# A change to a kernel

A Trainium2 kernel in Tile. Each change is traced through the code before it is run; then its result is given, and at the end why.

## The inputs

From the reference program:

~~~python
D_MODEL = 1024
BATCH = 1
SEQ = 256
DEPTH = 2
D_FF = 2816
EPS = 1e-6
Q_BLOCK = 128
NEG_INF = -1e30
MLA_HEADS = 8
MLA_NOPE_DIM = 64
MLA_ROPE_DIM = 32
MLA_V_DIM = 64
MLA_Q_RANK = 256
MLA_KV_RANK = 128
ROPE_BASE = 10000.0
DIFF_HEADS = 8
DIFF_HEAD_DIM = 32
POOL_WINDOWS = (2, 4, 8, 16)
POOL_GROUP = 128
POOL_WIDTH = POOL_GROUP * len(POOL_WINDOWS)
N_BRANCH = 3
BRANCH_WIDTH = 512
DIFF_QK = DIFF_HEADS * 2 * DIFF_HEAD_DIM
DIFF_V = DIFF_HEADS * 2 * DIFF_HEAD_DIM
GATE_WIDTH = N_BRANCH * D_MODEL
IN_SPLITS = (MLA_Q_RANK, MLA_KV_RANK, MLA_ROPE_DIM, DIFF_QK, DIFF_QK, DIFF_V, POOL_WIDTH, GATE_WIDTH)
IN_WIDTH = sum(IN_SPLITS)
kernel_name = "hybrid_mla_diffattn_pool_macaron"
~~~

The reference program's inputs, by name, type and shape:

~~~text
x: float32 [1, 256, 1024]
positions: int32 [1, 256]
ffn1_norm: float32 [2, 1024]
ffn1_w_gate: float32 [2, 1024, 2816]
ffn1_w_up: float32 [2, 1024, 2816]
ffn1_w_down: float32 [2, 2816, 1024]
mix_norm: float32 [2, 1024]
w_in: float32 [2, 1024, 5536]
mla_q_norm: float32 [2, 256]
mla_w_uq: float32 [2, 256, 768]
mla_kv_norm: float32 [2, 128]
mla_w_ukv: float32 [2, 128, 1024]
diff_lambda_q1: float32 [2, 32]
diff_lambda_k1: float32 [2, 32]
diff_lambda_q2: float32 [2, 32]
diff_lambda_k2: float32 [2, 32]
diff_subln: float32 [2, 64]
pool_w: float32 [2, 4, 128, 128]
pool_b: float32 [2, 4, 128]
pool_scale: float32 [2, 512]
w_branch: float32 [2, 3, 512, 1024]
w_out: float32 [2, 1024, 1024]
ffn2_norm: float32 [2, 1024]
ffn2_w_gate: float32 [2, 1024, 2816]
ffn2_w_up: float32 [2, 1024, 2816]
ffn2_w_down: float32 [2, 2816, 1024]
final_norm: float32 [1024]
~~~

## The kernel

This version passes the check below. Parts that the changes do not touch are left out, as marked.

~~~python
import math
from contextlib import ExitStack
import numpy as np
import concourse.bass as bass
import concourse.tile as tile
from concourse import mybir
from concourse.masks import make_identity
from concourse._compat import with_exitstack
F32 = mybir.dt.float32
F32R = mybir.dt.float32r
I32 = mybir.dt.int32
BF16 = mybir.dt.bfloat16
AF = mybir.ActivationFunctionType
ALU = mybir.AluOpType
AX = mybir.AxisListType
P = 128
D = 1024
S = 256
DEPTH = 2
DFF = 2816
EPS = 1e-6
KD = D // P
KF = DFF // P
NH = 8
ROPE_HALF = 16
MLA_SCALE = 96.0 ** -0.5
DIFF_SCALE = 32.0 ** -0.5
NEG = -1e30
def sevens(layer, pre):
    return (2048,) if (layer, pre) == (0, "ffn1") else (1024, 2048)
C_CQ, C_DQ, C_DK, C_DV, C_P, C_G = 0, 416, 928, 1440, 1952, 2464
SM_F1, SM_MX, SM_F2, SM_QN, SM_KVN, SM_SUB, SM_PB, SM_PS, SM_N = 0, 8, 16, 24, 26, 27, 28, 32, 36
SM_INV = SM_N * DEPTH
SM_RC = SM_INV + ROPE_HALF
SM_DS = SM_RC + 64
SM_SL = SM_DS + 4
SM_W = SM_SL + NH
def plan():
    tiles = []
    def add(name, layer, k, nk, c, nc_):
        tiles.append((name, layer, k, nk, c, nc_))
    def ffn(layer, pre):
        for c in range(0, 2 * DFF, 1024):
            blocks = range(c, min(c + 1024, 2 * DFF), 512)
            order = [(b, k) for k in (0, 4) for b in blocks] if c == 0 else [(b, k) for b in blocks for k in (0, 4)]
            if c // 2 in sevens(layer, pre):
                order = [(c, 0), (c + 512, 0), (c + 512, 4), (c, 4)]
            for b, k in order:
                add(f"{pre}_gu", layer, k, 4, b, 512)
        for half in range(2):
            for k in range(0, KF, 4):
                add(f"{pre}_w_down", layer, k, min(4, KF - k), half * 512, 512)
    for l in range(DEPTH):
        ffn(l, "ffn1")
        for c, n in ((C_CQ, 416), (C_P, 512), (C_DQ, 512)):
            for k in (0, 4):
                add("w_in", l, k, 4, c, n)
        add("mla_w_uq", l, 0, 2, 0, 768)
        add("ukv", l, 0, 1, 0, 1024)
        for c in (C_DK, C_DV):
            for k in (0, 4):
                add("w_in", l, k, 4, c, 512)
        add("pool", l, 0, 4, 0, 128)
        for half in range(2):
            for i in range(3):
                for k in (0, 4):
                    add("w_in", l, k, 4, C_G + i * D + half * 512, 512)
        for half in range(2):
            for i in (2, 0, 1):
                add(f"w_branch{i}", l, 0, 4, half * 512, 512)
        for half in range(2):
            for k in (0, 4):
                add("w_out", l, k, 4, half * 512, 512)
        ffn(l, "ffn2")
    return tiles
@with_exitstack
def trunk(ctx, tc, x, xt, positions, wall, small, lamrow, fnorm, out):
    nc = tc.nc
    offs, off = {}, 0
# ... lines 80 to 82 left out
    const = ctx.enter_context(tc.tile_pool(name="const", bufs=1))
    wp = ctx.enter_context(tc.tile_pool(name="wp", bufs=3))
    s8 = ctx.enter_context(tc.tile_pool(name="s8", bufs=1))
    tp = ctx.enter_context(tc.tile_pool(name="tp", bufs=2))
    sp = ctx.enter_context(tc.tile_pool(name="sp", bufs=4))
    pa = ctx.enter_context(tc.tile_pool(name="pa", bufs=4, space=bass.MemoryType.PSUM))
    pt = ctx.enter_context(tc.tile_pool(name="pt", bufs=3, space=bass.MemoryType.PSUM))
    po = ctx.enter_context(tc.tile_pool(name="po", bufs=1, space=bass.MemoryType.PSUM))
    def acc():
        return pa.tile([P, 512], F32, tag="acc", name="acc")
    def trp():
        return pt.tile([P, 512], F32, tag="tr", name="tr")
    def big(shape, dt, name):
        return s8.tile(shape, dt, tag="s8", name=name, bufs=7)
    def big2(shape, dt, name):
        return s8.tile(shape, dt, tag="y", name=name, bufs=3)
    h = const.tile([P, 2, D], F32, name="h")
    ident = const.tile([P, P], F32, name="ident")
    sm = const.tile([P, SM_W], F32, name="sm")
    mhalf = const.tile([P, 16], F32, name="mhalf")
    nc.scalar.dma_start(out=sm, in_=small)
    xT = s8.tile([P, KD, S], F32, tag="s8", name="xT", bufs=7)
    idle = const.tile([P, 256], BF16, name="idle")
    nc.vector.memset(idle, 0.0)
    ps_idle = trp()
    def idling(n):
        for i in range(n):
            nc.tensor.matmul(ps_idle[:, :256], lhsT=idle[:, :P], rhs=idle, start=True, stop=True)
    idling(24)
    make_identity(nc, ident)
    nc.vector.memset(mhalf, -0.5)
    def col(l, at, n=1):
        return sm[:, l * SM_N + at:l * SM_N + at + n]
    def wsrc(spec):
        _, _, _, nk, _, n = spec
        return wall[offs[spec]:offs[spec] + P * nk * n].rearrange("(p k n) -> p k n", p=P, k=nk)
    RAWS = 5
    latest = [None]
    def wraw(spec):
        latest[0] = spec
        raw = wp.tile([P, spec[3], spec[5]], F32, tag="raw", name="raw", bufs=RAWS)
        nc.sync.dma_start(out=raw, in_=wsrc(spec))
        return raw
    opening = []
    order_of = {t: i for i, t in enumerate(plan())}
    pending_splits = {}
    def wsplit(spec):
        if spec not in pending_splits:
            pending_splits[spec] = wsplit_now(spec)
        return pending_splits.pop(spec)
    def ahead():
        i = order_of[latest[0]] + 1
        if i < len(order_of):
            spec = plan()[i]
            pending_splits[spec] = wsplit_now(spec)
    def wsplit_now(spec):
        latest[0] = spec
        _, _, _, nk, _, n = spec
        raw = wp.tile([P, nk, n], F32, tag="raw", name="raw", bufs=RAWS)
        hi = wp.tile([P, nk, n], F32R, tag="hi", name="hi")
        lo = wp.tile([P, nk, n], F32R, tag="lo", name="lo")
        first = offs[spec] < 6 * P * 2048
        fl = lambda a: a.rearrange("p k n -> p (k n)")
        rawf, hif, lof = fl(raw), fl(hi), fl(lo)
        def split(ks):
            nc.scalar.copy(out=hif[:, ks], in_=rawf[:, ks])
            nc.vector.tensor_tensor(out=lof[:, ks], in0=rawf[:, ks], in1=hif[:, ks].bitcast(F32), op=ALU.subtract)
        if first:
            for k in range(nk):
                nc.sync.dma_start(out=raw[:, k], in_=wsrc(spec)[:, k])
                split(slice(k * n, (k + 1) * n))
                if opening:
                    opening.pop(0)()
            return hi, lo
        nc.sync.dma_start(out=raw, in_=wsrc(spec))
        step = nk * n // (1 if spec[0].startswith("ffn") else 2)
        for k in range(0, nk * n, step):
            split(slice(k, k + step))
        return hi, lo
    def mm3(ps, lh, ll, rh, rl, start, stop):
        nc.tensor.matmul(ps, lhsT=lh, rhs=rh, start=start, stop=False)
        nc.tensor.matmul(ps, lhsT=lh, rhs=rl, start=False, stop=False)
        nc.tensor.matmul(ps, lhsT=ll, rhs=rh, start=False, stop=stop)
    flat = lambda a: a.rearrange("p k n -> p (k n)")
    def parts(x):
        hi = wp.tile([P, 4, 512], F32R, tag="hi", name="hi")
        lo = wp.tile([P, 4, 512], F32R, tag="lo", name="lo")
        nc.scalar.copy(out=flat(hi), in_=flat(x))
        nc.vector.tensor_tensor(out=flat(lo), in0=flat(x), in1=flat(hi).bitcast(F32), op=ALU.subtract)
        return hi, lo
    class Seven:
        def __init__(self, xh, xl):
            self.xh, self.xl = xh, xl
            self.sh = None
        def stream(self, uh, ul):
            uf = big2([P, KD, S], F32, "uf")
            f = lambda a: a.rearrange("p k s -> p (k s)")
            nc.vector.tensor_tensor(out=f(uf), in0=f(uh).bitcast(F32), in1=f(ul).bitcast(F32), op=ALU.add)
            sf = big2([P, 4, 4, P], F32, "sf")
            a = lambda i, j: uf[:, 4 * j:4 * j + 4, i * P:(i + 1) * P]
            for dst, x, y, op in ((0, a(1, 0), a(1, 1), ALU.add), (1, sf[:, 0], a(0, 0), ALU.subtract),
                                  (2, a(0, 0), a(1, 0), ALU.subtract), (3, a(0, 1), sf[:, 1], ALU.subtract)):
                nc.vector.tensor_tensor(out=sf[:, dst], in0=x, in1=y, op=op)
            self.sh = big([P, 4, 4, P], F32R, "sh")
            self.sl = big([P, 4, 4, P], F32R, "sl")
            g = lambda x: x.rearrange("p s k q -> p (s k q)")
            nc.scalar.copy(out=g(self.sh), in_=g(sf))
            nc.vector.tensor_tensor(out=g(self.sl), in0=g(sf), in1=g(self.sh).bitcast(F32), op=ALU.subtract)
        def sums(self, specs):
            s11, s12, s22, self.s21 = specs
            self.b12, self.b11, self.b22 = wraw(s12), wraw(s11), wraw(s22)
            self.t1 = big2([P, 4, 512], F32, "t1")
            self.t2 = big([P, 4, 512], F32, "t2")
            sub = lambda o, x, y: nc.vector.tensor_tensor(out=flat(o), in0=flat(x), in1=flat(y), op=ALU.subtract)
            sub(self.t1, self.b12, self.b11)
            sub(self.t2, self.b22, self.t1)
            sub(self.b12, self.b22, self.b12)
            self.p1 = parts(self.b11)
        def more(self):
            self.b21 = wraw(self.s21)
            self.p5 = parts(self.t1)
        def product(self, ps, s, w, onto=False):
            for k in range(4):
                if isinstance(s, tuple):
                    tk = slice(s[0] * P, (s[0] + 1) * P)
                    xh, xl = self.xh(4 * s[1] + k)[:, tk], self.xl(4 * s[1] + k)[:, tk]
                else:
                    xh, xl = self.sh[:, s, k], self.sl[:, s, k]
                wh, wl = w[0][:, k, :], w[1][:, k, :]
                for n, (x, y) in enumerate(((xh, wh), (xh, wl), (xl, wh))):
                    nc.tensor.matmul(ps, lhsT=x, rhs=y, start=not onto and k == 0 and n == 0, stop=k == 3 and n == 2,
                                     skip_group_check=onto)
        def run(self, between):
            add = lambda o, x, y: nc.vector.tensor_tensor(out=o, in0=x, in1=y, op=ALU.add)
            tile_ = lambda name: tp.tile([P, 512], F32, tag="U", name=name, bufs=4)
            a = acc()
            self.product(a, (0, 0), self.p1)
            m1 = tile_("m1")
            nc.scalar.copy(out=m1, in_=a)
            p6 = parts(self.t2)
            d = acc()
            self.product(d, 0, self.p5)
            m5 = tile_("m5")
            nc.scalar.copy(out=m5, in_=d)
            nc.vector.tensor_tensor(out=flat(self.t1), in0=flat(self.b21), in1=flat(self.t2), op=ALU.subtract)
            between()
            p7 = parts(self.b12)
            b = acc()
            self.product(b, 1, p6)
            p2 = parts(self.b21)
            add(m1, b, m1)
            c = acc()
            self.product(c, 2, p7)
            p3 = parts(self.b22)
            u3 = tile_("u3")
            add(u3, c, m1)
            self.product(a, (0, 1), p2, True)
            p4 = parts(self.t1)
            add(m5, u3, m5)
            self.product(d, 3, p3, True)
            self.product(c, (1, 1), p4, True)
            ahead()
            c12 = tile_("c12")
            add(c12, d, m1)
            add(m1, c, m1)
            return (a, c12), (m1, m5)
    def gemm_tokens(specs, xh, xl, n, before=None, tail=1, early=None):
        ps = [acc(), acc()]
        last = specs[-1][2] + specs[-1][3] - 1
        parts = [[s] for s in specs[:-tail]] + [specs[-tail:]]
        for part in parts:
            w = [(s[2] + j, hi[:, j, :], lo[:, j, :]) for s in part for hi, lo in (wsplit(s),) for j in range(s[3])]
            if before and part is parts[-1]:
                before()
            if early and part is parts[0]:
                early()
            order = [(k, wh, wl, t) for k, wh, wl in w for t in range(2)]
            if part is parts[-1]:
                order.sort(key=lambda o: o[3])
            for k, wh, wl, t in order:
                tk = slice(t * P, (t + 1) * P)
                mm3(ps[t][:, :n], xh(k)[:, tk], xl(k)[:, tk], wh, wl, k == 0, k == last)
        return ps
    def rsqrt_mean(dst, src, n):
        nc.vector.tensor_scalar(out=dst, in0=src, scalar1=1.0 / n, scalar2=EPS, op0=ALU.mult, op1=ALU.add)
        nc.gpsimd.tensor_tensor(out=dst, in0=dst, in1=mhalf[:, :dst.shape[1]], op=ALU.pow)
    class Norm:
        def __init__(self, l, at):
            self.l, self.at = l, at
            self.hi = big([P, KD, S], F32R, "uhi")
            self.lo = big([P, KD, S], F32R, "ulo")
            self.ss = sp.tile([P, 2, 2], F32, tag="ss", name="ss", bufs=2)
        def half(self, n):
            for j in range(2):
                ps = trp()
                for i in range(2):
                    k = n * 4 + j * 2 + i
                    for t in range(2):
                        nc.tensor.transpose(
                            out=ps[:, (i * 2 + t) * P:(i * 2 + t + 1) * P],
                            in_=h[:, t, k * P:(k + 1) * P], identity=ident)
                for i in range(2):
                    k = n * 4 + j * 2 + i
                    g = col(self.l, self.at + k)
                    src = ps[:, i * S:(i + 1) * S]
                    nc.scalar.activation(out=self.hi[:, k, :], in_=src, func=AF.Identity, scale=g)
                    nc.vector.scalar_tensor_tensor(
                        out=self.lo[:, k, :], in0=src, scalar=g, in1=self.hi[:, k, :].bitcast(F32),
                        op0=ALU.mult, op1=ALU.subtract)
            self.squares(n)
        def first(self, k):
            g = col(self.l, self.at + k)
            nc.sync.dma_start(out=xT[:, k, :], in_=xt[k * P:(k + 1) * P])
            nc.vector.tensor_scalar(out=self.hi[:, k, :], in0=xT[:, k, :], scalar1=g, scalar2=None, op0=ALU.mult)
            nc.vector.scalar_tensor_tensor(out=self.lo[:, k, :], in0=xT[:, k, :], scalar=g,
                                           in1=self.hi[:, k, :].bitcast(F32), op0=ALU.mult, op1=ALU.subtract)
        def squares(self, n):
            for t in range(2):
                sq = tp.tile([P, 512], F32, tag="C", name="sq")
                nc.scalar.activation(out=sq, in_=h[:, t, n * 512:(n + 1) * 512], func=AF.Square,
                                     accum_out=self.ss[:, n, t:t + 1])
        def factor(self):
            self.r = sp.tile([P, 2], F32, tag="r", name="r", bufs=2)
            nc.vector.tensor_tensor(out=self.r, in0=self.ss[:, 0, :], in1=self.ss[:, 1, :], op=ALU.add)
            rsqrt_mean(self.r, self.r, D)
        def row(self):
            dg = tp.tile([P, 2, P], F32, tag="C", name="dg")
            for t in range(2):
                nc.vector.tensor_scalar(out=dg[:, t, :], in0=ident, scalar1=self.r[:, t:t + 1], scalar2=None, op0=ALU.mult)
            prb = trp()
            nc.tensor.matmul(prb[:, :S], lhsT=ones, rhs=dg.rearrange("p t q -> p (t q)"), start=True, stop=True)
            rb = tp.tile([P, S], F32, tag="rb", name="rb", bufs=1)
            nc.vector.tensor_copy(out=rb, in_=prb[:, :S])
            return rb
        def xh(self, k):
            return self.hi[:, k, :]
        def xl(self, k):
            return self.lo[:, k, :]
    def split_evac(hi, lo, src, scale=None):
        if scale is None:
            nc.scalar.copy(out=hi, in_=src)
            nc.vector.tensor_tensor(out=lo, in0=src, in1=hi.bitcast(F32), op=ALU.subtract)
        else:
            nc.scalar.activation(out=hi, in_=src, func=AF.Identity, scale=scale)
            nc.vector.scalar_tensor_tensor(out=lo, in0=src, scalar=scale, in1=hi.bitcast(F32),
                                           op0=ALU.mult, op1=ALU.subtract)
    def ffn(l, pre, u, following, midway=None):
        ghi, glo = [], []
        opened = bool(opening)
        def turned(c, g):
            for j in range(0, g[0].shape[1] // P, 2):
                ptr = trp()
                for i in range(2):
                    for t in range(2):
                        nc.tensor.transpose(out=ptr[:, (i * 2 + t) * P:(i * 2 + t + 1) * P],
                                            in_=g[t][:, (j + i) * P:(j + i + 1) * P], identity=ident)
                k = c // P + j
                if k % 8 == 0:
                    ghi.append(big([P, 8, S], F32R, "ghi"))
                    glo.append(big2([P, 8, S], F32R, "glo"))
                split_evac(ghi[k // 8][:, k % 8:k % 8 + 2, :].rearrange("p k s -> p (k s)"),
                           glo[k // 8][:, k % 8:k % 8 + 2, :].rearrange("p k s -> p (k s)"), ptr)
        pending = None
        for c in range(0, DFF, 512):
            n = min(512, DFF - c)
            if c == 1024 and midway:
                midway(g[0][:, :2])
            spec = lambda b, k: (f"{pre}_gu", l, k, 4, b, 512)
            if c == 0:
                ps = [[b() for _ in range(2)] for b in (acc, trp)]
                for k0 in (0, 4):
                    for m in range(2):
                        wh, wl = wsplit(spec(m * 512, k0))
                        for k in range(4):
                            for t in range(2):
                                tk = slice(t * P, (t + 1) * P)
                                mm3(ps[m][t], u.xh(k0 + k)[:, tk], u.xl(k0 + k)[:, tk], wh[:, k, :], wl[:, k, :],
                                    k0 + k == 0, k0 + k == KD - 1)
                if opened:
                    u.squares(0)
                    u.squares(1)
                u.factor()
                seven = Seven(u.xh, u.xl)
                if sevens(l, pre)[0] == 1024:
                    seven.stream(u.hi, u.lo)
            elif c in sevens(l, pre):
                rows = seven.run(lambda: turned(*pending))
                ps = [[rows[t][m] for t in range(2)] for m in range(2)]
            elif n == 512:
                ps = []
                for m in range(2):
                    ps.append(gemm_tokens([spec(2 * c + m * 512, k) for k in (0, 4)], u.xh, u.xl, 512))
                    if m == 0:
                        turned(*pending)
                        if c == 512 and not seven.sh:
                            seven.stream(u.hi, u.lo)
                    elif c + 512 in sevens(l, pre):
                        at = 2 * c + 1024
                        seven.sums([spec(at, 0), spec(at + 512, 0), spec(at + 512, 4), spec(at, 4)])
            else:
                both = gemm_tokens([spec(2 * c, k) for k in (0, 4)], u.xh, u.xl, 512, lambda: turned(*pending))
                ps = [[b[:, m * n:(m + 1) * n] for b in both] for m in range(2)]
            if c + 512 in sevens(l, pre):
                seven.more()
            elif c not in sevens(l, pre):
                ahead()
            g = []
            for t in range(2):
                r = u.r[:, t:t + 1]
                sg = tp.tile([P, n], F32, tag="B", name="sg")
                nc.scalar.activation(out=sg, in_=ps[0][t], func=AF.Silu, scale=r)
                gt = tp.tile([P, n], F32, tag="A", name="g", bufs=4)
                nc.vector.scalar_tensor_tensor(out=gt, in0=ps[1][t], scalar=r, in1=sg, op0=ALU.mult, op1=ALU.mult)
                g.append(gt)
            pending = c, g
        nxt = following() if following else None
        for half in range(2):
            pd = gemm_tokens([(f"{pre}_w_down", l, k, min(4, KF - k), half * 512, 512) for k in range(0, KF, 4)],
                             lambda k: ghi[k // 8][:, k % 8, :], lambda k: glo[k // 8][:, k % 8, :], 512,
                             tail=1 if nxt else 2, early=(lambda: turned(*pending)) if half == 0 else None)
            for t in range(2):
                hs = h[:, t, half * 512:(half + 1) * 512]
                nc.vector.scalar_tensor_tensor(out=hs, in0=pd[t], scalar=0.5, in1=hs, op0=ALU.mult, op1=ALU.add)
            if nxt:
                nxt.half(half)
            elif l == DEPTH - 1 and pre == "ffn2":
                last_half(half)
        return nxt
    cosk = const.tile([P, 2, ROPE_HALF], F32, name="cosk")
    sink = const.tile([P, 2, ROPE_HALF], F32, name="sink")
    cosq = const.tile([P, 2, ROPE_HALF], F32, name="cosq")
    sinq = const.tile([P, 2, ROPE_HALF], F32, name="sinq")
    mask = const.tile([P, S], F32, name="mask")
    ndist = const.tile([P, 2, S], F32, name="ndist")
    neglam = const.tile([P, DEPTH], F32, name="neglam")
    subc = const.tile([P, DEPTH], F32, name="subc")
    groups = [(0, range(p, NH, 2), P) for p in range(2)]
    groups += [(1, range(p + 4 * j, p + 4 * j + 4, 2), S) for j in range(2) for p in range(2)]
    def tables(after):
        pi = sp.tile([P, 2], I32, tag="pi", name="pi", bufs=1)
        pr = tp.tile([P, S], I32, tag="C", name="pr")
        nc.gpsimd.tensor_copy(out=pi, in_=after.bitcast(I32))
        nc.gpsimd.tensor_copy(out=pr[:, :2], in_=after.bitcast(I32))
        nc.scalar.dma_start(out=pi, in_=positions.rearrange("b (t p) -> (b p) t", p=P))
        nc.scalar.dma_start(out=pr, in_=positions.broadcast_to([P, S]))
        part = big([P, 2, 2, S], F32, "part")
        ci = sp.tile([P, 2, 2], I32, tag="ci", name="ci", bufs=1)
        cf = sp.tile([P, 2, 2], F32, tag="cf", name="cf", bufs=1)
        ri = tp.tile([P, 2, S], I32, tag="C", name="ri")
        rf = tp.tile([P, 2, S], F32, tag="B", name="rf")
# ... lines 433 to 449 left out
        pf = sp.tile([P, 2], F32, tag="pf", name="pf", bufs=1)
        nc.vector.tensor_copy(out=pf, in_=pi)
        ang = sp.tile([P, 2, ROPE_HALF], F32, tag="ang", name="ang", bufs=1)
        kk = sp.tile([P, 2, ROPE_HALF], F32, tag="kk", name="kk", bufs=1)
# ... lines 454 to 460 left out
        for bits in (5, 13, 21, 40):
            c = math.floor(rest * 2.0 ** bits) / 2.0 ** bits if bits < 40 else rest
            rest -= c
            nc.vector.scalar_tensor_tensor(out=ang, in0=kk, scalar=-c, in1=ang, op0=ALU.mult, op1=ALU.add)
# ... lines 465 to 472 left out
        lr = tp.tile([P, DEPTH, 4, 32], F32, tag="C", name="lr")
        nc.scalar.dma_start(out=lr.rearrange("p l f d -> p (l f d)"), in_=lamrow.broadcast_to([P, DEPTH * P]))
        lpr = tp.tile([P, DEPTH, 2, 32], F32, tag="C", name="lpr")
        nc.vector.tensor_tensor(out=lpr, in0=lr[:, :, 0::2, :], in1=lr[:, :, 1::2, :], op=ALU.mult)
        le = sp.tile([P, DEPTH, 2], F32, tag="le", name="le", bufs=1)
# ... lines 478 to 484 left out
    def rope(eng, dst1, dst2, x1, x2, cos, sin, shape, out_shape=None):
        tmp = [sp.tile(shape, F32, tag="rt", name="rt", bufs=4) for _ in range(4)]
        eng.tensor_tensor(out=tmp[0], in0=x1, in1=cos, op=ALU.mult)
        eng.tensor_tensor(out=tmp[1], in0=x2, in1=sin, op=ALU.mult)
        eng.tensor_tensor(out=tmp[2], in0=x2, in1=cos, op=ALU.mult)
        eng.tensor_tensor(out=tmp[3], in0=x1, in1=sin, op=ALU.mult)
        b = [t.broadcast_to(out_shape) if out_shape else t for t in tmp]
        eng.tensor_tensor(out=dst1, in0=b[0], in1=b[1], op=ALU.subtract)
        eng.tensor_tensor(out=dst2, in0=b[2], in1=b[3], op=ALU.add)
    def mixing(l, u, following):
        wi = lambda c, n: [("w_in", l, k, 4, c, n) for k in (0, 4)]
        ps = gemm_tokens(wi(C_CQ, 416), u.xh, u.xl, 416)
        u.factor()
        rb = u.row()
        sq2 = sp.tile([P, 2, 2], F32, tag="sq2", name="sq2", bufs=2)
        r2 = sp.tile([P, 2], F32, tag="r2", name="r2", bufs=2)
        nc.vector.tensor_tensor(out=r2, in0=u.r, in1=u.r, op=ALU.mult)
        for t in range(2):
            for i, (a, b) in enumerate(((0, 256), (256, 384))):
                sq = tp.tile([P, 512], F32, tag="C", name="sq")
# ... lines 505 to 512 left out
        for t in range(2):
            nc.vector.tensor_scalar(out=sq2[:, t, :], in0=sq2[:, t, :], scalar1=u.r[:, t:t + 1], scalar2=None, op0=ALU.mult)
            c = tp.tile([P, 512], F32, tag="B", name="c")
            nc.vector.tensor_scalar(out=c[:, :256], in0=ps[t][:, :256], scalar1=sq2[:, t, 0:1], scalar2=None, op0=ALU.mult)
            nc.vector.tensor_scalar(out=c[:, 256:384], in0=ps[t][:, 256:384], scalar1=sq2[:, t, 1:2], scalar2=None, op0=ALU.mult)
            kr = sp.tile([P, 32], F32, tag="kr", name="kr", bufs=2)
# ... lines 519 to 522 left out
        cTh = tp.tile([P, 3, S], F32R, tag="cTh", name="cTh", bufs=1)
        cTl = tp.tile([P, 3, S], F32R, tag="cTl", name="cTl", bufs=1)
# ... lines 525 to 532 left out
        def gemm_dims(c, evac):
            w = [wsplit(spec) for spec in wi(c, 512)]
            for j in range(2):
                ps = acc()
                for i in range(2):
                    m = j * 2 + i
                    for k in range(KD):
                        wh, wl = w[k // 4]
                        mm3(ps[:, i * S:(i + 1) * S], wh[:, k % 4, m * P:(m + 1) * P], wl[:, k % 4, m * P:(m + 1) * P],
                            u.xh(k), u.xl(k), k == 0, k == KD - 1)
                evac(j, ps.rearrange("p (i s) -> p i s", i=2))
        def scaled(dst, const_):
            def evac(j, ps):
                for i in range(2):
                    nc.vector.scalar_tensor_tensor(out=dst[:, j * 2 + i, :], in0=ps[:, i, :], scalar=const_(j * 2 + i), in1=rb,
                                                   op0=ALU.mult, op1=ALU.mult)
            return evac
        yT = {}
        gemm_dims(C_P, scaled(pT, lambda j: 1.0))
        for j in range(2):
            ptr = trp()
# ... lines 554 to 557 left out
            for i in range(2):
                src = ptr[:, i * S:(i + 1) * S]
                if j * 2 + i < 3:
                    split_evac(cTh[:, j * 2 + i, :], cTl[:, j * 2 + i, :], src, col(l, SM_QN + j * 2 + i))
                else:
                    for e, copy in enumerate((nc.scalar.copy, nc.vector.tensor_copy)):
                        copy(out=k8[64:96, 4 * e:4 * e + 4, :],
                             in_=src[64:96].rearrange("p (o s) -> p o s", o=1).broadcast_to([32, 4, S]))
        gemm_dims(C_DQ, scaled(dqT, lambda j: sm[:, SM_DS + j:SM_DS + j + 1]))
        qns = []
        uqh, uql = wsplit(("mla_w_uq", l, 0, 2, 0, 768))
        for t in range(2):
            cb = cosq[:, t:t + 1, :].broadcast_to([P, 4, 16])
            sb = sinq[:, t:t + 1, :].broadcast_to([P, 4, 16])
            for j in range(2):
                ps = acc()
                for k in range(2):
                    tk, cs_ = slice(t * P, (t + 1) * P), slice(j * 384, (j + 1) * 384)
                    mm3(ps[:, :384], cTh[:, k, tk], cTl[:, k, tk], uqh[:, k, cs_], uql[:, k, cs_], k == 0, k == 1)
                psv = ps[:, :384].rearrange("p (h d) -> p h d", d=96)
                qn = tp.tile([P, 4, 96], F32, tag="qn", name="qn", bufs=4)
                qns.append((t, j, qn))
                qr = sp.tile([P, 4, 32], F32, tag="qr", name="qr", bufs=2)
# ... lines 581 to 584 left out
        for j in range(4):
            ps = acc()
            for i in range(2):
                m = j * 2 + i
                cs_ = slice(m * 64, (m + 1) * 64)
                mm3(ps[:64, i * S:(i + 1) * S], kvh[:, 0, cs_], kvl[:, 0, cs_], cTh[:, 2, :], cTl[:, 2, :], True, True)
            nc.vector.tensor_copy(out=kT[:64, 2 * j:2 * j + 2, :].rearrange("p i s -> p (i s)"), in_=ps[:64])
        for t in range(2):
            ps = acc()
            tk = slice(t * P, (t + 1) * P)
            mm3(ps, cTh[:, 2, tk], cTl[:, 2, tk], kvh[:, 0, 512:], kvl[:, 0, 512:], True, True)
            nc.scalar.copy(out=v8[:, 0, t, :], in_=ps)
        for t, j, qn in qns:
# ... lines 598 to 602 left out
        def scores_mla(g):
            qt, hds, nk = groups[g]
            ps = trp()
            for i, hd in enumerate(hds):
                nc.tensor.matmul(ps[:, i * nk:(i + 1) * nk], lhsT=qT[:, hd, qt * P:(qt + 1) * P], rhs=kT[:, hd, :nk],
                                 start=True, stop=True)
            return ps
        def scores_diff(g):
            qt, hds, nk = groups[g]
            ps = [trp(), trp()]
            for i, hd in enumerate(hds):
                for m in range(2):
                    a = ((hd % 2) * 2 + m) * 32
                    nc.tensor.matmul(ps[m][:, i * nk:(i + 1) * nk], lhsT=dqT[a:a + 32, hd // 2, qt * P:(qt + 1) * P],
                                     rhs=dkT[a:a + 32, hd // 2, :nk], start=True, stop=True)
            return ps
        def softmax(g, ps, bias, sums, slope):
            qt, hds, nk = groups[g]
            nh = len(hds)
            e = tp.tile([P, 512], F32, tag="A", name="e", bufs=4)
            mx = sp.tile([P, 4], F32, tag="mx", name="mx")
# ... lines 624 to 630 left out
            for i, hd in enumerate(hds):
                sl = slice(i * nk, (i + 1) * nk)
                nc.scalar.activation(out=e[:, sl], in_=e[:, sl], func=AF.Exp, bias=mx[:, i:i + 1],
                                     scale=-(2.0 ** -(hd + 1)) if slope else -1.0, accum_out=sums[:, i:i + 1])
            return e
        def attend(g, e, v, o):
            qt, hds, nk = groups[g]
# ... lines 638 to 640 left out
            eT = tp.tile([P, 512], F32, tag="C", name="eT")
# ... lines 642 to 648 left out
        def heads(ap):
            return ap.rearrange("p (h d) -> p h d", h=NH)
        def over64(ap):
            return ap.rearrange("p (h o) -> p h o", o=1).broadcast_to([P, NH, 64])
        def finish(branch, qt, o1, scale):
            y = yT[branch]
            ptr = trp()
            for j in range(4):
                nc.tensor.transpose(out=ptr[:, j * P:(j + 1) * P], in_=o1[:, j * P:(j + 1) * P], identity=ident)
            split_evac(y[:, 0, :, qt * P:(qt + 1) * P], y[:, 1, :, qt * P:(qt + 1) * P],
                       ptr.rearrange("p (j q) -> p j q", j=4), scale)
        def normalised(o, sums):
            rs = sp.tile([P, NH], F32, tag="rs", name="rs")
            nc.vector.reciprocal(out=rs, in_=sums)
            o1 = tp.tile([P, 512], F32, tag="B", name="o1")
            nc.vector.tensor_tensor(out=heads(o1), in0=heads(o), in1=over64(rs), op=ALU.mult)
            return o1
        yT[0] = big2([P, 2, 4, S], F32R, "y0")
        late = []
        for qt in range(2):
            o = po.tile([P, 512], F32, tag="o", name="o")
            sums = sp.tile([P, NH], F32, tag="sum", name="sums")
            for g in range(6):
# ... lines 672 to 674 left out
                hs = slice(hds[0], hds[-1] + 1, 2)
                e = softmax(g, scores_mla(g), mask[:, S - nk:], sums[:, hs], False)
                attend(g, e, v8[:, 0], o)
            late.append((0, qt, normalised(o, sums), None))
            if qt == 1:
                finish(*late.pop(0))
        gemm_dims(C_DK, scaled(dkT, lambda j: 1.0))
        ps = gemm_tokens(wi(C_DV, 512), u.xh, u.xl, 512)
        for t in range(2):
# ... lines 684 to 702 left out
        for j in range(2):
            ps = acc()
            for i in range(2):
                g = 2 * j + i
                nc.tensor.matmul(ps[:, i * S:(i + 1) * S], lhsT=pw[:, g, :], rhs=pT[:, g, :], start=True, stop=True)
            y = tp.tile([P, 2, S], F32, tag="C", name="yp")
            for i in range(2):
# ... lines 710 to 714 left out
        for qt in range(2):
            o = po.tile([P, 512], F32, tag="o", name="o")
            s0 = sp.tile([P, NH], F32, tag="sum", name="s0")
            s1 = sp.tile([P, NH], F32, tag="sum1", name="s1", bufs=2)
            for g in range(6):
# ... lines 720 to 724 left out
                sc = scores_diff(g)
                e0 = softmax(g, sc[0], bs, s0[:, sl2], True)
                e1 = softmax(g, sc[1], bs, s1[:, sl2], True)
                cf = sp.tile([P, 4], F32, tag="cfd", name="cfd")
                nc.vector.reciprocal(out=cf[:, :nh], in_=s1[:, sl2])
# ... lines 730 to 737 left out
            sq = tp.tile([P, 512], F32, tag="C", name="sq")
            nc.vector.tensor_tensor(out=sq, in0=o1, in1=o1, op=ALU.mult)
            hs = sp.tile([P, NH], F32, tag="hs", name="hs")
# ... lines 741 to 746 left out
        rh = sp.tile([P, 2], F32, tag="rh", name="rh", bufs=2)
# ... lines 748 to 755 left out
        def merged(half):
            for j in range(2):
                ptr = trp()
                for i in range(2):
                    for t in range(2):
                        nc.tensor.transpose(out=ptr[:, (i * 2 + t) * P:(i * 2 + t + 1) * P],
                                            in_=m[:, half, t, (2 * j + i) * P:(2 * j + i + 1) * P], identity=ident)
                split_evac(mT[half][:, 0, 2 * j:2 * j + 2, :].rearrange("p k s -> p (k s)"),
                           mT[half][:, 1, 2 * j:2 * j + 2, :].rearrange("p k s -> p (k s)"), ptr, 0.5)
        m = big([P, 2, 2, 512], F32, "m")
        mT = big([P, 2, 4, S], F32R, "mT0"), big([P, 2, 4, S], F32R, "mT1")
        for half in range(2):
            for n, i in enumerate((2, 0, 1)):
                while n == 2 and late:
                    finish(*late.pop(0))
                ps = gemm_tokens([(f"w_branch{i}", l, 0, 4, half * 512, 512)],
                                 lambda k: yT[i][:, 0, k, :], lambda k: yT[i][:, 1, k, :], 512)
                if half and n == 0:
                    merged(0)
                for t in range(2):
                    mh = m[:, half, t, :]
                    gt = gate[i][:, t, half * 512:(half + 1) * 512]
                    if n == 0:
                        nc.vector.scalar_tensor_tensor(out=mh, in0=gt, scalar=1.0, in1=ps[t], op0=ALU.add, op1=ALU.mult)
                    else:
                        tmp = tp.tile([P, 512], F32, tag="C", name="tmp")
                        nc.vector.scalar_tensor_tensor(out=tmp, in0=gt, scalar=1.0, in1=ps[t], op0=ALU.add, op1=ALU.mult)
                        nc.vector.tensor_tensor(out=mh, in0=mh, in1=tmp, op=ALU.add)
        nxt = following()
        for half in range(2):
            ps = gemm_tokens([("w_out", l, k, 4, half * 512, 512) for k in (0, 4)],
                             lambda k: mT[k // 4][:, 0, k % 4, :], lambda k: mT[k // 4][:, 1, k % 4, :], 512,
                             (lambda: merged(1)) if half == 0 else None)
            for t in range(2):
                hs = h[:, t, half * 512:(half + 1) * 512]
                nc.vector.tensor_tensor(out=hs, in0=ps[t], in1=hs, op=ALU.add)
            nxt.half(half)
        return nxt
    ones = const.tile([P, P], F32, name="ones")
    nc.vector.memset(ones, 1.0)
    hf = {}
    def last_half(n):
        if n == 0:
            hf["fn"] = big([P, D], F32, "fn")
            nc.scalar.dma_start(out=hf["fn"], in_=fnorm.broadcast_to([P, D]))
            hf["ss"] = sp.tile([P, 2, 2], F32, tag="ss", name="ss", bufs=2)
            hf["o"] = big([P, 2, D], F32, "of")
            hf["r"] = sp.tile([P, 2], F32, tag="r", name="r", bufs=2)
        ss, o, r = hf["ss"], hf["o"], hf["r"]
        ns = slice(n * 512, (n + 1) * 512)
        for t in range(2):
            sq = tp.tile([P, 512], F32, tag="C", name="sq")
            nc.scalar.activation(out=sq, in_=h[:, t, ns], func=AF.Square, accum_out=ss[:, n, t:t + 1])
            rt, s_ = r[:, t:t + 1], ss[:, n, t:t + 1]
            nc.vector.tensor_tensor(out=o[:, t, ns], in0=h[:, t, ns], in1=hf["fn"][:, ns], op=ALU.mult)
            if n == 0:
                nc.vector.tensor_scalar(out=rt, in0=s_, scalar1=1.0 / D, scalar2=EPS, op0=ALU.mult, op1=ALU.add)
                continue
            nc.vector.scalar_tensor_tensor(out=rt, in0=s_, scalar=1.0 / D, in1=rt, op0=ALU.mult, op1=ALU.add)
            nc.gpsimd.tensor_tensor(out=rt, in0=rt, in1=mhalf[:, :1], op=ALU.pow)
            nc.vector.tensor_scalar(out=o[:, t, :512], in0=o[:, t, :512], scalar1=rt, scalar2=None, op0=ALU.mult)
            nc.sync.dma_start(out=out[t * P:(t + 1) * P, :512], in_=o[:, t, :512])
            nc.scalar.activation(out=o[:, t, 512:], in_=o[:, t, 512:], func=AF.Identity, scale=rt)
            nc.scalar.dma_start(out=out[t * P:(t + 1) * P, 512:], in_=o[:, t, 512:])
    u = Norm(0, SM_F1)
    u.first(0)
    opening += [lambda k=k: u.first(k) for k in range(1, KD)] + [lambda: None] * 5
    opening += [lambda t=t, n=n: nc.sync.dma_start(out=h[:, t, n * 512:(n + 1) * 512],
                                                   in_=x[t * P:(t + 1) * P, n * 512:(n + 1) * 512])
                for n in range(2) for t in range(2)]
    for l in range(DEPTH):
        u = ffn(l, "ffn1", u, lambda: Norm(l, SM_MX), tables if l == 0 else None)
        u = mixing(l, u, lambda: Norm(l, SM_F2))
        u = ffn(l, "ffn2", u, (lambda: Norm(l + 1, SM_F1)) if l + 1 < DEPTH else None)
def packed_weights(inputs):
    arrays = {k: inputs[k] for k in ("ffn1_w_down", "w_in", "mla_w_uq", "w_out", "ffn2_w_down")}
    for pre in ("ffn1", "ffn2"):
        w = [inputs[f"{pre}_w_{n}"] for n in ("gate", "up")]
        arrays[f"{pre}_gu"] = np.concatenate([m[:, :, c:c + 512] for c in range(0, DFF, 512) for m in w], axis=2)
    ukv = inputs["mla_w_ukv"].reshape(DEPTH, P, NH, 2, 64)
    arrays["ukv"] = ukv.transpose(0, 1, 3, 2, 4).reshape(DEPTH, P, 1024)
    arrays["pool"] = inputs["pool_w"].reshape(DEPTH, 4 * P, P)
    for i in range(3):
        arrays[f"w_branch{i}"] = inputs["w_branch"][:, i]
    parts = []
    for name, l, k, nk, c, n in plan():
        block = arrays[name][l, k * P:(k + nk) * P, c:c + n]
        parts.append(block.reshape(nk, P, n).transpose(1, 0, 2).reshape(-1))
    return np.concatenate(parts)
def packed_small(inputs):
    small = np.zeros((P, SM_W), np.float32)
    for l in range(DEPTH):
        b = l * SM_N
        for at, name in ((SM_F1, "ffn1_norm"), (SM_MX, "mix_norm"), (SM_F2, "ffn2_norm"), (SM_QN, "mla_q_norm"),
                         (SM_KVN, "mla_kv_norm"), (SM_PB, "pool_b"), (SM_PS, "pool_scale")):
            v = inputs[name][l].reshape(-1, P)
            small[:, b + at:b + at + v.shape[0]] = v.T
        small[:64, b + SM_SUB] = inputs["diff_subln"][l]
        small[64:, b + SM_SUB] = inputs["diff_subln"][l]
    small[:, SM_INV:SM_INV + ROPE_HALF] = np.float32(10000.0) ** (-np.arange(ROPE_HALF, dtype=np.float32) / ROPE_HALF)
    for j in range(4):
        small[:64, SM_DS + j] = np.float32(DIFF_SCALE) * np.float32(2.0) ** (2 * j + 1)
        small[64:, SM_DS + j] = np.float32(DIFF_SCALE) * np.float32(2.0) ** (2 * j + 2)
    small[:, SM_SL:SM_SL + NH] = np.float32(2.0) ** -np.arange(1, NH + 1)
    for g in range(4):
        small[:, SM_RC + g * 16:SM_RC + (g + 1) * 16] = np.float32(1) / np.minimum(np.arange(16) + 1, 2 << g).astype(np.float32)
    return small
def kernel(**inputs):
    import concourse.bacc as bacc
    from concourse.bass_utils import run_bass_kernel_spmd
    inputs = {k: np.asarray(v) for k, v in inputs.items()}
    arrays = {
        "x": np.ascontiguousarray(inputs["x"].reshape(S, D)),
        "xt": np.ascontiguousarray(inputs["x"].reshape(S, D).T),
        "positions": np.ascontiguousarray(inputs["positions"].reshape(1, S)),
        "wall": packed_weights(inputs),
# ... lines 872 to 876 left out
    aps = [nc.dram_tensor(k, a.shape, mybir.dt.from_np(a.dtype), kind="ExternalInput").ap() for k, a in arrays.items()]
    out = nc.dram_tensor("out", (S, D), F32, kind="ExternalOutput").ap()
    with tile.TileContext(nc) as tc:
        trunk(tc, *aps, out)
    r = run_bass_kernel_spmd(nc, [arrays], core_ids=[0])
    return r.results[0]["out"].reshape(1, S, D)
~~~

## The check

Each version is built for the chip and then run in the instruction-level simulator with its race detector on. The run must end, and the outputs must be finite and agree with the reference within bounds. A version can fail by a data race, a semaphore race, a deadlock, NaN or inf, wrong values, a read of memory that it has not written, or a refusal by the build. The simulator fills memory that was never written with NaN and refuses most reads of bytes that still belong to an earlier tile. Tile gives a tile its slot at its first write; tiles of one tag take their slots in the order in which the code first writes them, while other ready work may be reordered; a deadlock over slots is found when the kernel is built.

## Change 1, to the kernel above

~~~diff
--- before.py
+++ after.py
@@ -27,7 +27,7 @@
 DIFF_SCALE = 32.0 ** -0.5
 NEG = -1e30
 def sevens(layer, pre):
-    return (2048,) if (layer, pre) == (0, "ffn1") else (1024, 2048)
+    return (2048,) if (layer, pre) == (0, "ffn1") else (1536,)
 C_CQ, C_DQ, C_DK, C_DV, C_P, C_G = 0, 416, 928, 1440, 1952, 2464
 SM_F1, SM_MX, SM_F2, SM_QN, SM_KVN, SM_SUB, SM_PB, SM_PS, SM_N = 0, 8, 16, 24, 26, 27, 28, 32, 36
 SM_INV = SM_N * DEPTH
@@ -197,8 +197,8 @@
             sub(self.t1, self.b12, self.b11)
             sub(self.t2, self.b22, self.t1)
             sub(self.b12, self.b22, self.b12)
+        def more(self):
             self.p1 = parts(self.b11)
-        def more(self):
             self.b21 = wraw(self.s21)
             self.p5 = parts(self.t1)
         def product(self, ps, s, w, onto=False):
@@ -219,33 +219,33 @@
             self.product(a, (0, 0), self.p1)
             m1 = tile_("m1")
             nc.scalar.copy(out=m1, in_=a)
-            p6 = parts(self.t2)
+            p2 = parts(self.b21)
             d = acc()
             self.product(d, 0, self.p5)
             m5 = tile_("m5")
             nc.scalar.copy(out=m5, in_=d)
+            between()
+            p6 = parts(self.t2)
+            self.product(a, (0, 1), p2, True)
             nc.vector.tensor_tensor(out=flat(self.t1), in0=flat(self.b21), in1=flat(self.t2), op=ALU.subtract)
-            between()
-            p7 = parts(self.b12)
+            p3 = parts(self.b22)
             b = acc()
             self.product(b, 1, p6)
-            p2 = parts(self.b21)
+            u2 = tile_("u2")
+            add(u2, b, m1)
+            p4 = parts(self.t1)
+            self.product(d, 3, p3, True)
+            p7 = parts(self.b12)
+            c = acc()
+            self.product(c, (1, 1), p4)
+            add(u2, d, u2)
+            self.product(b, 2, p7, True)
+            ahead()
+            c21 = tile_("c21")
             add(m1, b, m1)
-            c = acc()
-            self.product(c, 2, p7)
-            p3 = parts(self.b22)
-            u3 = tile_("u3")
-            add(u3, c, m1)
-            self.product(a, (0, 1), p2, True)
-            p4 = parts(self.t1)
-            add(m5, u3, m5)
-            self.product(d, 3, p3, True)
-            self.product(c, (1, 1), p4, True)
-            ahead()
-            c12 = tile_("c12")
-            add(c12, d, m1)
-            add(m1, c, m1)
-            return (a, c12), (m1, m5)
+            add(m5, m1, m5)
+            add(c21, c, m1)
+            return (a, u2), (c21, m5)
     def gemm_tokens(specs, xh, xl, n, before=None, tail=1, early=None):
         ps = [acc(), acc()]
         last = specs[-1][2] + specs[-1][3] - 1
@@ -370,15 +370,17 @@
                 ps = [[rows[t][m] for t in range(2)] for m in range(2)]
             elif n == 512:
                 ps = []
+                if c + 512 in sevens(l, pre):
+                    at = 2 * c + 1024
+                    last = latest[0]
+                    seven.sums([spec(at, 0), spec(at + 512, 0), spec(at + 512, 4), spec(at, 4)])
+                    latest[0] = last
                 for m in range(2):
                     ps.append(gemm_tokens([spec(2 * c + m * 512, k) for k in (0, 4)], u.xh, u.xl, 512))
                     if m == 0:
                         turned(*pending)
                         if c == 512 and not seven.sh:
                             seven.stream(u.hi, u.lo)
-                    elif c + 512 in sevens(l, pre):
-                        at = 2 * c + 1024
-                        seven.sums([spec(at, 0), spec(at + 512, 0), spec(at + 512, 4), spec(at, 4)])
             else:
                 both = gemm_tokens([spec(2 * c, k) for k in (0, 4)], u.xh, u.xl, 512, lambda: turned(*pending))
                 ps = [[b[:, m * n:(m + 1) * n] for b in both] for m in range(2)]
@@ -819,7 +821,7 @@
             nc.scalar.dma_start(out=out[t * P:(t + 1) * P, 512:], in_=o[:, t, 512:])
     u = Norm(0, SM_F1)
     u.first(0)
-    opening += [lambda k=k: u.first(k) for k in range(1, KD)] + [lambda: None] * 5
+    opening += [lambda: None] + [lambda k=k: u.first(k) for k in range(1, KD)] + [lambda: None] * 7
     opening += [lambda t=t, n=n: nc.sync.dma_start(out=h[:, t, n * 512:(n + 1) * 512],
                                                    in_=x[t * P:(t + 1) * P, n * 512:(n + 1) * 512])
                 for n in range(2) for t in range(2)]
~~~

### Trace

1. The diff in order.
 - `sevens`: every ffn except layer 0 `ffn1` moves from `(1024, 2048)` to `(1536,)`. This alters plan order and which c blocks call `run`.
 - `Seven.sums`/`more`: `self.p1 = parts(self.b11)` moves into `more`. Tags hi, lo, raw.
 - `Seven.run`: products are reordered and `u2`, `c21` replace `u3`, `c12`. Tags hi, lo, U, four acc banks.
 - `ffn`: `sums` runs before both gemms of its c block, with `latest[0]` saved and restored. Tags raw, y, s8.
 - `opening`: one `None` in front and seven after the `u.first` entries, instead of none and five. Touches `xT`, `u.hi`, `u.lo`, `h`.

2. Plan order against `ahead` (1536 case). The c=512 block ends with `ahead()` after (1536,4), which splits (2048,0). At c=1024, `at` = 3072 and `sums` raws (3584,0), (3072,0), (3584,4). `latest[0]` returns to (2048,0). The gemms pop (2048,0), then split (2048,4), (2560,0), (2560,4). `more` raws (3072,4), and the `ahead` inside `run` takes the next plan entry. The plan for c=3072 lists (3072,0), (3584,0), (3584,4), (3072,4), so that entry is (4096,0), exactly what c=2048 asks for. No split is stranded.

3. Can raw (5 slots) or hi/lo (3) lock up with `sums` earlier? Raw: (2048,0) takes r1, the three held tiles r2 to r4, (2048,4) r5, (2560,0) r1 once its earlier split is done, (2560,4) r5, and `b21` a slot freed by a split. `b11` frees at `p1`. Hi: (2048,0) h1, (2048,4) h2, (2560,0) h3, (2560,4) h1, p1 h2, p5 h3, p2 h1, p6 h2 after P1's product, p3 h3 after P5's, p4 h1 after `self.product(a, (0, 1), p2, True)`, p7 h2 after p6's, `ahead` h3 after p3's. Each awaited product is written earlier in code and needs no later tile, so no cycle forms.

4. Tags y (3) and s8 (7). For 1536: `glo` 0, `uf`, `sf` at c=512, `t1` at c=1024 in a freed slot, `glo` 1 at c=1536 in another, `glo` 2 at c=2560 after `p4` has read `t1`. With s8: uhi, ulo, ghi 0, sh, sl, t2, ghi 1 make seven, and ghi 2 follows the last reads of t2, sh and sl. For layer 0 `ffn1`, xT and `part` are additional, but their readers all stand earlier in code. Space holds.

5. Does the algebra of `run` hold? S1=A21+A22, S2=S1-A11, S3=A11-A21, S4=A12-S2; T1=B12-B11, T2=B22-T1, T3=B22-B12. a=P1, copied to m1, then a+=A12·B21, giving C11. d=S1·T1=P5, copied to m5, then d+=S4·B22. b=S2·T2, so u2=P1+b, and then u2+=d gives C12. c=A22·(B21-T2). b+=S3·T3, so m1 becomes P1+P6+P7, m5+=m1 gives C22 and c21=c+m1 gives C21. The returned rows are (C11, C12), (C21, C22), correct. `t1` is overwritten only after `p5` read it in `more`.

6. PSUM in `run`. a, d and b resume with `start` false after copies or adds read them. The Trainium skill's PSUM page says a matmul without `first_mm` accumulates where the bit is set and that engine reads and writes do not change the bits. Each group has its own bank, so no other `first_mm` clears it. `c` begins with `start` true. U has four tiles: m1, m5, u2, c21. Sound.

7. Now `opening`. The new list, by index: 0 is `None`; 1 to 7 are `u.first(1)` to `u.first(7)`; 8 to 14 are `None` (seven); 15 to 18 are the `h` loads in order (n=0,t=0), (n=0,t=1), (n=1,t=0), (n=1,t=1). Total 19.

8. Are xh and xl written before use? `wsplit_now` pops one entry per k where `first` is true. A gu tile is P·2048 elements, so `offs[spec] < 6 * P * 2048` covers six tiles, assuming offsets run consecutively through the plan (their lines are left out). Tile (0,0) pops 0 to 3: None, first 1, 2, 3; its matmuls use k 0 to 3, with `u.first(0)` called outside. Tile (512,0) pops 4 to 7: first 4 to 7. Tile (0,4) uses k 4 to 7 after that. Those operands are ready.

9. Are the `h` loads issued before `h` is read? The c==0 branch makes exactly four `wsplit` calls, with nothing pending beforehand: 16 pops, indices 0 to 15. Tile (0,4) pops 8 to 11, all `None`. Tile (512,4) pops 12 to 15: three `None` and the load of `h[:, 0, 0:512]`. Then, since `opened` is true, the code runs

 `u.squares(0)`
 `u.squares(1)`

 which read `h[:, t, n * 512:(n + 1) * 512]` for t=0,1 and n=0,1 as `in_` of a Square with `accum_out`. At that point indices 16, 17 and 18 still sit in the list.

10. Could anything else have written `h[:, 1, :512]`, `h[:, 0, 512:]` or `h[:, 1, 512:]` earlier? `h` is a const tile. Its printed writers are these loads, the w_down residual in `ffn`, and the w_out residual in `mixing`; the last two come later. The remaining loads are popped by `ahead()` at the end of c==0, on tile (1024,0), after the squares in code. Tile tracks dependencies in traced order, so the later load becomes a write after the read and cannot supply it. The old list had 7+5+4=16 entries, and its four loads were indices 12 to 15, all within those 16 pops. The new list overshoots by three.

11. Consequence: `squares(0)` at t=1 reads 512 columns of `h` that no instruction has written, and `squares(1)` does so for both t. The simulator holds NaN there. If the run went on, NaN would enter `ss`, then `u.r`, then every gate in layer 0. This happens on every schedule.

12. Weighing: the reordered product chain, slots and plan order close. The certain fault is the early read of three quarters of `h` in the first ffn, met before any `Seven` work. The forecast is a read of never-written memory; the NaN it carries is the nearest alternative label.

Verdict before the run: it reads memory that it has not written, or goes out of bounds (chance of passing: 3 in 100).

### Result

The version read memory that it had not written, or went out of bounds.

~~~text
RuntimeError: Attempt to read data for sbuf tensor h_79 (id: 6) accessed memory that's uninitialized
~~~

## Trying a fix

Steps 7 to 10 found this: `h_79` in the message is the const tile `h`. `opening` holds 1+7+7+4 = 19 entries for 16 pops, so three loads trail `u.squares(0)` and `u.squares(1)`. The list must hold at most 16 again: four padding entries keep the leading `None` and the one-piece delay of every `u.first`.

~~~diff
--- before.py
+++ after.py
@@ -822,5 +822,5 @@
     u = Norm(0, SM_F1)
     u.first(0)
-    opening += [lambda: None] + [lambda k=k: u.first(k) for k in range(1, KD)] + [lambda: None] * 7
+    opening += [lambda: None] + [lambda k=k: u.first(k) for k in range(1, KD)] + [lambda: None] * 4
     opening += [lambda t=t, n=n: nc.sync.dma_start(out=h[:, t, n * 512:(n + 1) * 512],
                                                    in_=x[t * P:(t + 1) * P, n * 512:(n + 1) * 512])
~~~

The list becomes 1+7+4+4 = 16, so the `h` loads are pops 12 to 15, all inside tile (512,4) and ahead of both squares. `u.first(4)` to `u.first(7)` still precede tile (0,4). No space is added. The remaining risk is a fault in the reordered `Seven.run` that the early stop hid; its slot order, plan order and products were recounted without a cycle or a wrong term, so a pass is likely. Chance of passing: 89 in 100.

The patched version passed the check.

The run confirms that four padding entries let the build and the simulator check pass, with the rest of change 1 in place; the patched version was not run on a chip. The patch cures the fault, since all four loads now come before the squares in code. It gives up three entries of padding, so the `h` loads keep the pops they had before the change. Draining `opening` before `u.squares(0)` would be another place.

## Why change 1 failed

The rule comes from the code and the check: a load must be issued in the code before its reader, because Tile orders a load written later as a write after that read and cannot make it supply the data. Before the change 7 + 5 + 4 = 16 entries matched the 16 pops of the c == 0 block, and nothing else protected these lines. A chip would be harmed too: ScalarE would sum squares of whatever SBUF held, and `u.r` scales every gate of that ffn (not run).

The trace in hindsight. The forecast was right, and steps 9 and 10 decided it: 16 pops against 19 entries. Step 8 rested on an assumption about offsets, since the lines that fill `offs` are left out; the message and the passing run fit it. The patched version differs from the failing one only in the opening list, so its pass settles the doubts of steps 2 to 6 on plan order, slots, the algebra and PSUM for the simulator, not for the chip.

To carry over. When a list of deferred loads is padded or reordered, count for each reader the pops that happen before it, and check that the index, counted from 0, of every load that this reader needs falls below that count.
